# A change to a kernel

A Trainium2 kernel in raw Bass. Each change is traced through the code before it is run; then its result is given, and at the end why.

## The inputs

From the reference program:

~~~python
D_MODEL = 1024
BATCH = 1
SEQ = 512
DEPTH = 2
GRID_W = 64
CTX_LEN = 256
N_MIXERS = 2
N_FNET_LAYERS = (DEPTH + 1) // 2
N_RWKV_LAYERS = DEPTH // 2
N_VRES_LAYERS = N_RWKV_LAYERS - 1
FNET_GROUPS = 4
FNET_GROUP_DIM = D_MODEL // FNET_GROUPS
HEAD_SIZE = 64
N_HEADS = D_MODEL // HEAD_SIZE
D_DECAY_LORA = 64
D_AAA_LORA = 64
D_MV_LORA = 32
D_GATE_LORA = 128
N_DIRS = 2
N_EXPERTS = 16
D_EXPERT = 1024
CAPACITY_FACTOR = 2
NORM_EPS = 1e-6
LNX_EPS = 64e-5
HEAD_DIM = 64
N_GROUP_HEADS = 4
GROUP_WIDTH = N_GROUP_HEADS * HEAD_DIM
MIX_WIDTH = 4 * GROUP_WIDTH
MLA_Q_RANK = 256
MLA_KV_RANK = 128
MLA_NOPE = 64
MLA_ROPE = 32
MLA_V = 64
SWA_KV_HEADS = 2
SWA_WINDOW = 128
IDX_HEADS = 8
IDX_DIM = 32
DSA_TOPK = 256
FOX_HEADS = 4
D_FF = 4 * D_MODEL
ROPE_THETA = 10000.0
Q_BLOCK = 128
EPS = 1e-6
IN_WIDTH = sum(IN_SPLITS)
_drawn_inputs = setup_inputs
def setup_inputs(seed=0):
    out = dict(first_inputs(seed))
    for name, value in second_inputs(seed + 1).items():
        if name != "x":
            out[name + "_2"] = value
    return out
def setup_inputs(seed=0):
    import zlib
    import numpy as np
    out = dict(_drawn_inputs(seed))
    spreads = {}
    factors = {'ada_b': 3.033,
     'fnet_bo': 7.535,
     'rw_w1': 3.38,
     'rw_w2': 3.361,
     'rw_lnx_b': 8.0,
     'mla_q_norm_2': 8.0,
     'mla_kv_norm_2': 5.794,
     'swa_sinks_2': 8.0,
     'fox_b_f_2': 3.88}
    for name, (base, spread) in spreads.items():
        noise = np.random.default_rng([zlib.crc32(name.encode()), seed]).standard_normal(out[name].shape)
        drawn = base * np.exp(spread * noise) if base else spread * noise
        out[name] = __import__('jax').numpy.asarray(drawn.astype(out[name].dtype))
    for name, factor in factors.items():
        out[name] = (out[name] * factor).astype(out[name].dtype)
    return out
~~~

## The kernel

This version passes the check below. Parts that the changes do not touch are left out, as marked.

~~~python
# ... lines 1 to 6 stand in the diff
KT = D // 128
NX, NC = 512, 256
NE = 16
CAPX, CAPC = 2 * NX // NE, 2 * NC // NE
FILL = CAPX + CAPC
HALF = 512
# ... lines 13 to 17 left out
CH, GC = 64, 4
NCH, NCX = (NX + NC) // CH, NX // CH
# ... lines 20 to 26 left out
for _name, _w in [("c", 16), ("ada_b", 96), ("norm_g", 32), ("fnet_bo", 8), ("final_g", 8), ("mix", 48),
                  ("rwp", 81), ("router", 256), ("layer2", 54), ("final2", 8)]:
# ... lines 29 to 33 left out
for _name, _w in [("ident", 128), ("ones", 128), ("headones", 128), ("iota_row", CAPX), ("rows", 6),
                  ("chunk", 780), ("level", 12 * CH), ("strict", 2 * CH), ("incl", 2 * CH),
                   ("eye2", CH)]:
# ... lines 37 to 41 left out
for _name, _w in [("cos64", 512), ("sin64", 512), ("cos32", 512), ("sin32", 512), ("rot64", 128), ("rot32", 128),
                  ("causal", 896), ("hide", 256), ("upto", 896)]:
# ... lines 44 to 48 left out
for _name, _w in [("C", 2 * 129), ("S", 2 * 128), ("cx", 2 * 257), ("cc", 129), ("sx", 2 * 255), ("sc", 127), ("alt", 386), ("w128", 1024)]:
# ... lines 50 to 57 left out
}
RK_PE, RK_DVE, RK_ACT, RK_POOL = [], [], [], []
for _d in range(2):
    _a = 1 - _d
# ... lines 62 to 73 stand in the diff
    RK_PE += [("bk", _a, 2), ("am", _a, 2), ("ar", _d, 2), ("bc", _d, 2), ("y", _d, 2)]
    RK_DVE += [("pp",)] if _d else []
# ... lines 76 to 118 stand in the diff
        RK_FREE[_name] = {_b: [(_e, _s, _was - _before) for _e, _s in _steps] for _b in RK_READ[_name] if _b in _last
                          for _was, _steps in [_last[_b]]}
        for _b, _steps in RK_READ[_name].items():
            _last[_b] = (_before, _steps)
# ... lines 123 to 125 left out
ATTENTION = [(_v, _i) for _v in VARIANTS for _i in range(NX // 128)]
# ... lines 127 to 146 left out
for _u in range(len(ATTENTION)):
    _more = _u + 1 < len(ATTENTION)
# ... lines 149 to 155 left out
TURNED = ["cqi0", "cqi1", "cki", "akr", "bk", "bq0", "qr0", "qr1", "bq1", "cq0", "cq1", "ck0", "ck1"]
AT_BANK, AT_FREE = {}, {}
_read = {}
for _j, _name in enumerate(AT_PE):
    _k = _name[0]
    _b = {"L": _name[-1], "T": 4 + _name[-1] % 2 if _k == "T" else 0, "A": 6, "OT": 7}.get(_k, _j % 8)
    _by = {"L": ("act", "exp"), "T": ("act", "pt"), "A": ("dve", "ev"), "OT": ("act", "ot"), "rot": ("dve", "r")}.get(_k, ("act", _k)) + _name[1:]
    if _k == "x" and _name[1] in TURNED:
        _by = ("dve", "u") + _name[1:]
    if _name in (("uq", 2), ("uq", 3)):
        _by = ("dve", "u", TURNED[4 + _name[1]])
    if _k == "ss":
        _by = ("act", "root")
# ... lines 169 to 174 left out
    def next(self, *name):
        at = place_in(self.order, name)
        n, self.last = at - self.last, at
        assert n > 0, name
        return n
    def one(self, *name):
        n = self.next(*name)
        assert n == 1, name
        return n
# ... lines 184 to 206 left out
EX_BANK = {
# ... lines 208 to 232 left out
        self.bank, self.width = 0, 8
# ... lines 234 to 237 left out
    def next(self, name):
        self.t[name].n += 1
        return self.t[name].at()
    def first_bank(self):
        self.bank = 0
# ... lines 243 to 279 left out
def build(nc, slabs_d, vecs_d, tabs1_d, tabs2_d, aux_d, lora_d, x_d, ctx_d, out_d, kv_d):
# ... lines 281 to 284 left out
    stack = ExitStack()
    with stack:
        def sb(name, shape):
            return stack.enter_context(nc.sbuf_tensor(name, shape, f32))
        def sem(name):
            return stack.enter_context(nc.semaphore(name))
        ring = [sb(f"ring{s}", [128, KT, HALF]) for s in range(RING)]
        resx, resc = sb("resx", [128, KT, NX]), sb("resc", [128, KT, NC])
        hx, hc = sb("hx", [128, KT, NX]), sb("hc", [128, KT, NC])
        vecs, tabs1 = sb("vecs_sb", [128, NVEC]), sb("tabs1_sb", [128, NTAB1])
        mod = sb("mod", [128, 2, 6, KT, 2])
        mods = mod[:, :, :, :, :].rearrange("p l j k c -> p (l j k) c")
# ... lines 297 to 303 stand in the diff
        kv_staged, kv_stored, k_loaded, v_loaded, g_loaded = (sem(n) for n in ("kv_staged", "kv_stored", "k_loaded", "v_loaded", "g_loaded"))
        ex_filled, ex_drained, ex_drained_act = (sem(n) for n in ("ex_filled", "ex_drained", "ex_drained_act"))
        norm_dve, norm_act, norm_pe, norm_pool = (sem(n) for n in ("norm_dve", "norm_act", "norm_pe", "norm_pool"))
# ... lines 307 to 313 left out
        class K:
            wrong = set()
            banks = P
# ... lines 317 to 369 left out
        aff = aff_wide[:, :, 0:NE]
# ... lines 371 to 386 left out
        index = stack.enter_context(nc.sbuf_tensor("index", [128, 2], mybir.dt.uint32))
# ... lines 388 to 419 left out
        sqs, o = cut(work, o, NX), o + NX
# ... lines 421 to 424 left out
        lnx, o = cut(work, o, 2), o + 2
# ... lines 426 to 429 left out
        NT, MT = [], []
# ... lines 431 to 433 left out
        T = MT
        bd, o = cut(work, o, 768), o + 768
        kd, o = cut(work, o, 768), o + 768
# ... lines 437 to 439 left out
        Ex, o = cut(work, o, NX), o + NX
        XX, o = cut(work, o, 2, NCH, CH), o + 2 * 768
        NL, o = cut(work, o, NCH, CH), o + 768
        WU, o = cut(work, o, NCH, 2 * CH), o + 2 * 768
        Vt, o = cut(work, o, NCH, CH), o + 768
        kn, o = cut(work, o, 768), o + 768
        ksum, o = cut(work, o, NX), o + NX
        ksr, o = cut(work, o, NX), o + NX
        bonus, o = cut(work, o, NX), o + NX
        assert o <= rw0 + 2 * KT * 768 + 3 * 768, o
        X, XT = XX[:, 0, :, :], XX[:, 1, :, :]
# ... lines 451 to 460 left out
        ar = [cut(ring_b, at, NCH, 2 * CH) for at in (0, 1536)]
        E3 = ring_b[:, 3072:3840]
        Z = [Zs[:, d * CH:(d + 1) * CH] for d in range(2)]
        ETd, ETa = ([ETs[:, (2 * q + d) * NCH:(2 * q + d + 1) * NCH] for d in range(2)] for q in range(2))
        At, Bc, Rt = [], [], []
# ... lines 466 to 469 left out
        eye2 = tab("eye2")
# ... lines 471 to 531 left out
        OT = hx
# ... lines 533 to 575 left out
        CHUNKED = "p (c n) -> p c n"
        def rk_done(engine, p, *name):
            order = {"pe": RK_PE, "dve": RK_DVE, "act": RK_ACT, "pool": RK_POOL}[engine]
            return {"pe": rk_pe, "dve": rk_dve, "act": rk_act, "pool": rk_pool}[engine], rk_count(order, p, name)
        def rk_bank(*name):
            return P[list(RK_READ[name])[0]]
        block = stack.enter_context(nc.Block())
        @block.sync
        def _(sp):
# ... lines 585 to 597 left out
            def experts(l, first, apart):
                ahead = RING if l == 0 else 2 * RING
                others = {1: ("act", "g0"), 3: ("dve", "hid0"), 5: ("act", "g1"), 7: ("dve", "hid1"), 10: ("dve", "ys0"), 11: ("dve", "ys1")}
                def pair(i, last=False):
                    by_pe = 0
                    for q in range(12):
                        if q in others:
                            engine, step = others[q]
# ... lines 606 to 667 left out
        def _(pe):
# ... lines 669 to 723 left out
            def late_slab(n):
                pe.wait_ge(slab_loaded[me.slot()], me.landed())
                w = me.next_slab()
                bank, q = (P[5], n) if n < 4 else (P[6], n - 4) if n < 6 else (P[5], n - 6) if n < 10 else (P[4], n - 10)
# ... lines 728 to 822 left out
            def moe(l, ctx):
# ... lines 824 to 889 left out
                with me.loop("expert_ctx" if ctx else "expert", NE // 2) as i:
                    def bank(name):
                        b, engine, step, before = EX_BANK[ctx][name]
# ... lines 893 to 1040 left out
                    if k < KT - 1:
                        m.then_inc(mix_used, 1)
                if what != "r":
                    pe.drain().then_inc(slab_used, 1)
# ... lines 1045 to 1060 stand in the diff
                    if last:
                        pe.wait_ge(*rk_done(engine, p + last[0], *order[last[1] - 1]))
                pe.sem_inc(pe_steps)
                return [P[b] for b in RK_READ[name]]
            def chunks(b):
                return range(GC * b, GC * b + GC)
            def first_levels(p, d, *groups):
                for b in groups:
# ... lines 1069 to 1071 left out
                    m.then_inc(rk_pe, rk.one("x0", d, b))
            def turned_values(p):
                pe.wait_ge(v_loaded, p * 16 + 16)
                for h, cc in enumerate((range(0, 8), range(8, NCH))):
# ... lines 1076 to 1078 left out
                    m.then_inc(rk_pe, rk.one("vt", h))
            def lora_products(p, d):
                if d == 0:
                    pe.wait_ge(k_loaded, p * 32 + 64)
                for h, (at, n) in enumerate(((NC, NX), (0, NC))):
                    outw, outa = banks(p, "pre", d, h)
                    pe.matmul(outw[:, 0:n], wa2[two[d], 0:128], HW[two[d], at:at + n], start=True, stop=True)
                    pe.matmul(outa[:, 0:n], wa2[two[1 - d], 128:256], HA[two[1 - d], at:at + n], start=True, stop=True).then_inc(rk_pe, rk.next("pre", d, h))
            def key_sums(p):
                for h, (at, n) in enumerate(((0, NC), (NC, NX))):
                    out, = banks(p, "kn", h, after=[("act", 0, "kq")])
                    mm(out[:, 0:n], headones, kn[:, at:at + n], 0, 1).then_inc(rk_pe, rk.next("kn", h))
            def head_sums(p, name, x, engine, step):
                out, = banks(p, name, after=[(engine, 0) + step])
                mm(out[:, :], headones, x, 0, 1).then_inc(rk_pe, rk.next(name))
            def gate_product(p):
                pe.wait_ge(g_loaded, p * 16 + 16)
                out, = banks(p, "gate", after=[("act", 0, "var")])
                mm(out[:, :], g2p, HG, 0, 1).then_inc(rk_pe, rk.next("gate"))
            def values_in(p, d):
                for b in range(3):
                    out, = banks(p, "mv", d, b, after=[("act", 0, "vt", 1), ("dve", 1 - d, "mt", d, b)])
# ... lines 1101 to 1127 stand in the diff
                for name, src in (("sb", bd), ("sk", kd)):
                    out, = banks(p, name, d, b, after=[("dve", 0, "kds", d)])
                    for q, c in enumerate(chunks(b)):
                        m = heads2(out[:, q * 128:q * 128 + n], src[:, c * CH:(c + 1) * CH], ar[d][:, c, 0:n])
                    m.then_inc(rk_pe, rk.next(name, d, b))
            def turned_keys(p, d, b):
                out, = banks(p, "bk", d, b)
                for q, c in enumerate(chunks(b)):
                    for h, src in enumerate((bd, kd)):
                        m = turn2(out[:, q * 128 + h * CH:q * 128 + (h + 1) * CH], src[:, c * CH:(c + 1) * CH])
                m.then_inc(rk_pe, rk.next("bk", d, b))
                out, = banks(p, "am", d, b)
                for q, c in enumerate(chunks(b)):
# ... lines 1141 to 1147 stand in the diff
            def chunk_matrices(p, d, b):
                out, = banks(p, "ar", d, b, after=[("act", 0, "wu", d, b)] + [("pool", 1 - d, "qm", d, b)] * (b > 0))
                for q, c in enumerate(chunks(b)):
                    m = heads2(out[:, q * 128:q * 128 + CH], WU[:, c, 0:CH], BK[d][:, c, 0:CH])
                    if b:
                        m = heads2(out[:, q * 128 + CH:(q + 1) * 128], WU[:, c, 0:CH], QB[d][:, c - GC, :])
                m.then_inc(rk_pe, rk.one("ar", d, b))
# ... lines 1155 to 1158 left out
                m.then_inc(rk_pe, rk.one("bc", d, b))
                if b:
                    out, = banks(p, "y", d, b)
                    for q, c in enumerate(chunks(b)):
                        heads2(out[:, q * CH:(q + 1) * CH], WU[:, c, CH:128], QB[d][:, c - GC, :], 0, 2)
                        m = heads2(out[:, q * CH:(q + 1) * CH], Vt[:, c, :], QK[d][:, c - GC, :], 1, 2)
                    m.then_inc(rk_pe, rk.one("y", d, b))
            lora_products(-1, 0)
            key_sums(-1)
            for b in range(3):
# ... lines 1169 to 1174 stand in the diff
                    if d == 0:
                        turned_values(p)
                    first_levels(p, d, 0)
                    lora_products(p, a)
                    first_levels(p, d, 1, 2)
# ... lines 1180 to 1196 stand in the diff
                    scores(p, a, 1)
                    inverse_times(p, d, 1)
                    inverse_times(p, d, 2)
                    if d == 0:
                        head_sums(p, "mean", Y, "dve", ("yf", 1))
# ... lines 1202 to 1208 left out
            pe.wait_ge(*rk_done("dve", KT - 1, *RK_DVE[-1]))
            pe.wait_ge(*rk_done("act", KT - 1, *RK_ACT[-1]))
# ... lines 1211 to 1215 left out
            pe.wait_ge(*rk_done("dve", KT, "res"))
# ... lines 1217 to 1235 left out
            with me.loop("layer", 2) as l:
# ... lines 1237 to 1268 left out
                def logits(u, pair):
# ... lines 1270 to 1272 left out
                    outs = []
# ... lines 1274 to 1295 left out
                def times_values(u, h):
# ... lines 1297 to 1300 left out
                    vt, vc = values(v, h)
# ... lines 1302 to 1479 left out
        def _(act):
# ... lines 1481 to 1600 left out
            ONE = lambda z, n=GC: z.rearrange(CHUNKED, c=n)
            def copied(p, dst, src, *name):
                act.wait_ge(*rk_done("pe", p, *({"nt": "sb"}.get(name[0], name[0]),) + name[1:]))
                act.activation(dst, src, ACT.Copy).then_inc(rk_act, rk.next(*name))
# ... lines 1605 to 1607 left out
            def squared_keys(p):
                act.wait_ge(k_loaded, p * 32 + 64)
                act.activation(kn, ktile, ACT.Square, scale=pp[:, 4:5]).then_inc(rk_act, rk.next("kq"))
            def sigmoids(p, d):
                act.wait_ge(*(rk_done("dve", p, "pp") if d == 0 else rk_done("dve", p - 1, "kds", 0)))
                for h, (names, lo, hi) in enumerate(((("pw", "pa"), GC, NCH), (("pwc", "pac"), 0, GC))):
                    n = (hi - lo) * CH
                    act.wait_ge(*rk_done("pe", p, "pre", d, h))
# ... lines 1616 to 1621 stand in the diff
                act.wait_ge(*rk_done("pe", p, *name))
                act.activation(dst, bank, ACT.Ln, bias=bias, scale=scale).then_inc(rk_act, rk.next(*name))
            def key_logs(p):
                logs(p, kn[:, 0:NC], rk_bank("kn", 0)[:, 0:NC], eps[:, 0:1], 1.0, "kn", 0)
                logs(p, kn[:, NC:768], rk_bank("kn", 1)[:, :], eps[:, 0:1], 1.0, "kn", 1)
            def key_roots(p):
                act.wait_ge(*rk_done("act", p, "kn", 1))
                act.activation(kn, kn, ACT.Exp, scale=-0.5).then_inc(rk_act, rk.next("kr"))
            def variance_logs(p):
                logs(p, sqs, rk_bank("var")[:, :], eps[:, 1:2], 1.0 / CH, "var")
            def variance_roots(p):
                act.wait_ge(*rk_done("act", p, "var"))
                act.activation(sqs, sqs, ACT.Exp, scale=-0.5).then_inc(rk_act, rk.next("rs"))
            def squares(p):
                act.wait_ge(*rk_done("dve", p, "cen"))
                act.activation(sqs, Yc, ACT.Square).then_inc(rk_act, rk.next("sq"))
            def affine(p):
                act.wait_ge(*rk_done("dve", p, "yn"))
                act.activation(Yc, Yc, ACT.Identity, bias=lnx[:, 1:2], scale=lnx[:, 0:1]).then_inc(rk_act, rk.next("aff"))
            def decays(p, d):
                act.wait_ge(*rk_done("dve", p, "scan", d))
# ... lines 1643 to 1646 left out
                act.activation(E3.rearrange(CHUNKED, c=NCH), incl, ACT.Exp, scale=-DECAY).then_inc(rk_act, rk.next("exps", d))
            def score_copy(p, d, b):
                if b:
                    act.wait_ge(*rk_done("pe", p, "sb", d, b))
                    act.activation(QB[d][:, GC * b - GC:GC * b, :], ONE(rk_bank("sb", d, b)[:, :])[:, :, CH:128], ACT.Copy)
                copied(p, NT[d][:, GC * b:GC * b + GC, :], ONE(rk_bank("sb", d, b)[:, :])[:, :, 0:CH], "nt", d, b)
            def key_copies(p, d, b):
                copied(p, BK[d][:, GC * b:GC * b + GC, :], ONE(rk_bank("bk", d, b)[:, :]), "bk", d, b)
# ... lines 1655 to 1663 stand in the diff
                score_copy(-1, 0, b)
                key_copies(-1, 0, b)
            assert rk.rest() == 0
            for p in range(KT):
                for d in range(2):
                    a = 1 - d
                    if d == 0:
                        turned_values(p)
                    sigmoids(p, a)
                    if d == 1:
# ... lines 1674 to 1685 stand in the diff
                            decays(p, a)
                        if l == 3 and d == 1:
                            affine(p)
# ... lines 1689 to 1714 left out
            with me.loop("layer", 2) as l:
# ... lines 1716 to 1720 left out
                def copied(dst, src, *name, scale=1.0):
                    act.wait_ge(*at_done("pe", l, *name))
                    act.activation(dst, src, ACT.Copy, scale=scale).then_inc(at_act, ak.one(*name))
# ... lines 1724 to 1831 left out
        def _(v):
# ... lines 1833 to 1845 left out
            def bc(x, *shape):
                return x.to_broadcast(list(shape))
# ... lines 1848 to 1934 left out
            def moe(l, ctx):
# ... lines 1936 to 1957 left out
                af, am = aff[:, 0:tiles, :], amax[:, 0:tiles]
# ... lines 1959 to 2109 left out
            def r_of(slot):
                return Rx[:, bass.ds(slot, 1), :].rearrange("p a b -> p (a b)")
            def parameters(p):
# ... lines 2113 to 2116 left out
                v.tensor_scalar(column(9), column(5), -1.0, 1.0, ALU.mult, ALU.add).then_inc(rk_dve, rk.next("pp"))
            def totals(p, d):
                v.wait_ge(*rk_done("act", p - 1 if d == 0 else p, "exps", d))
                v.tensor_copy(ETd[d], ETa[d]).then_inc(rk_dve, rk.one("et", d))
            def first_levels(p, d):
                for b in range(3):
                    v.wait_ge(*rk_done("pe", p, "x0", d, b))
# ... lines 2124 to 2136 stand in the diff
                    c = CHAIN[d][j]
                    v.scalar_tensor_tensor(Z[d], rk_bank("z", d, j)[:, 0:CH], ETd[d][:, c:c + 1], Bc[d][:, c, :], ALU.mult, ALU.add).then_inc(rk_dve, rk.next("z", d, j))
                else:
                    v.tensor_tensor(Y, Y, P[7][:, :], ALU.add).then_inc(rk_dve, rk.next("yf", d))
            def scan(p, d):
                v.wait_ge(*rk_done("act", p, "pac", d))
# ... lines 2143 to 2146 left out
                m.then_inc(rk_dve, rk.next("scan", d))
            def normed_keys(p):
                v.wait_ge(*rk_done("act", p, "kr"))
                v.scalar_tensor_tensor(kn, ktile, column(4), kn, ALU.mult, ALU.mult).then_inc(rk_dve, rk.next("kkn"))
            def raw_keys(p, d):
                v.wait_ge(*rk_done("act", p, "ka", d))
# ... lines 2153 to 2171 stand in the diff
                cs_, xb = slice(GC * b, GC * b + GC), slice(GC * b - GC, GC * b)
                incl_d = bc(tab("incl")[:, d * CH:(d + 1) * CH].unsqueeze(1), 128, GC, CH)
                v.wait_ge(*rk_done("pe", p, "sk", d, b))
                p3 = rk_bank("sk", d, b)[:, :].rearrange(CHUNKED, c=GC)
                if b:
                    v.tensor_tensor(QK[d][:, xb, :], p3[:, :, CH:128], incl_d, ALU.mult)
                v.tensor_tensor(MT[d][:, cs_, :], p3[:, :, 0:CH], bc(tab("strict")[:, d * CH:(d + 1) * CH].unsqueeze(1), 128, GC, CH), ALU.mult).then_inc(rk_dve, rk.next("mt", d, b))
            def centred(p):
                v.wait_ge(*rk_done("pe", p, "mean"))
                v.scalar_tensor_tensor(Yc, rk_bank("mean")[:, :], -1.0 / CH, Y, ALU.mult, ALU.add).then_inc(rk_dve, rk.next("cen"))
            def normed(p):
                v.wait_ge(*rk_done("act", p, "rs"))
                v.tensor_tensor(Yc, Yc, sqs, ALU.mult).then_inc(rk_dve, rk.next("yn"))
            def with_bonus(p):
                v.wait_ge(*rk_done("act", p, "aff"))
                v.tensor_tensor(Yc, Yc, bonus, ALU.add).then_inc(rk_dve, rk.next("res1"))
            def gated(p):
                v.wait_ge(*rk_done("pe", p, "gate"))
                v.wait_ge(*rk_done("dve", p, "res1"))
                v.tensor_tensor(r_of(p), Yc, rk_bank("gate")[:, :], ALU.mult).then_inc(rk_dve, rk.next("res"))
            def bonuses(p):
                v.wait_ge(*rk_done("pe", p, "bonus"))
                v.tensor_tensor(bonus, rk_bank("bonus")[:, :], vtile[:, NC:768], ALU.mult).then_inc(rk_dve, rk.one("bonus"))
            def chunk_matrices(p, d, b):
                cs_, xb = slice(GC * b, GC * b + GC), slice(GC * b - GC, GC * b)
# ... lines 2197 to 2200 left out
                v.tensor_tensor(At[d][:, cs_, :], p3[:, :, 0:CH], bc(eye2.unsqueeze(1), 128, GC, CH), ALU.add).then_inc(rk_dve, rk.one("ar", d, b))
                v.wait_ge(*rk_done("pe", p, "bc", d, b))
                p3 = rk_bank("bc", d, b)[:, 0:256].rearrange(CHUNKED, c=GC)
                v.tensor_tensor(Bc[d][:, cs_, :], p3, bc(ETd[d][:, cs_].unsqueeze(2), 128, GC, CH), ALU.mult).then_inc(rk_dve, rk.one("bc", d, b))
                if b:
# ... lines 2206 to 2208 left out
                    if d == 0:
                        v.tensor_copy(y, p2).then_inc(rk_dve, rk.one("y", d, b))
                    else:
                        v.tensor_tensor(y, y, p2, ALU.add).then_inc(rk_dve, rk.one("y", d, b))
            def first_state(p, d):
                v.wait_ge(*rk_done("dve", p, "bc", d, 2))
                v.tensor_copy(Z[d], Bc[d][:, CHAIN[d][0], :]).then_inc(rk_dve, rk.one("zi", d))
# ... lines 2216 to 2219 left out
            v.memset(eps[:, 1:2], 64e-5)
            v.drain()
            parameters(-1)
# ... lines 2223 to 2229 stand in the diff
            v.drain().then_inc(rk_dve, rk.rest())
            for p in range(KT):
                for d in range(2):
                    a = 1 - d
                    if d == 1:
# ... lines 2235 to 2267 stand in the diff
                    masked_scores(p, a, 2)
                    chunk_matrices(p, d, 1)
                    chunk_matrices(p, d, 2)
# ... lines 2271 to 2487 left out
        def _(pool):
# ... lines 2489 to 2528 left out
            def masked_scores(p, d, b):
                xb = slice(GC * b - GC, GC * b)
                pool.wait_ge(*rk_done("act", p, "nt", d, b))
                pool.tensor_tensor(QB[d][:, xb, :], QB[d][:, xb, :], tab("incl")[:, d * CH:(d + 1) * CH].unsqueeze(1).to_broadcast([128, GC, CH]),
                                   ALU.mult).then_inc(rk_pool, rk.next("qm", d, b))
# ... lines 2534 to 2538 left out
            for p in range(KT):
                for d in range(2):
                    for l in range(6):
                        mask = levels[:, d, l, :].unsqueeze(1).to_broadcast([128, GC, CH])
                        for b in range(3):
                            cs_ = slice(GC * b, GC * b + GC)
                            before = p - 1 if d == 0 else p
                            if l == 0:
                                pool.wait_ge(*rk_done("act", before, "wu", 1 - d, b))
                                pool.wait_ge(*rk_done("act", before, "nt", d, b))
# ... lines 2549 to 2555 stand in the diff
                                m = pool.tensor_tensor(XT[:, cs_, :], NL[:, cs_, :], eye2.unsqueeze(1).to_broadcast([128, GC, CH]), ALU.add)
                            m.then_inc(rk_pool, rk.one("nl", d, l, b))
                    masked_scores(p, 1 - d, 1)
                    masked_scores(p, 1 - d, 2)
# ... lines 2560 to 2641 left out
    for name, T, at in (("x", 512, 0), ("c", 256, 257)):
# ... lines 2643 to 2701 left out
    (acq, ackv, akr, bq, bk, bv, cq, ck, cv, cqi, cki, cw, dq, dk, dv, df) = cols
# ... lines 2703 to 2759 left out
~~~

## The check

Each version is built for the chip and then run in the instruction-level simulator with its race detector on. The run must end, and the outputs must be finite and agree with the reference within bounds. A version can fail by a data race, a semaphore race, a deadlock, NaN or inf, wrong values, a read of memory that it has not written, or a refusal by the build. The simulator fills memory that was never written with NaN and refuses most reads of bytes that still belong to an earlier tile.

## Change 1, to the kernel above

~~~diff
--- before.py
+++ after.py
@@ -1,6 +1,7 @@
 import concourse.bass as bass
 from concourse import mybir
 from contextlib import ExitStack, contextmanager
+import itertools
 import math
 import numpy as np
 D = 1024
@@ -62,12 +63,12 @@
     _z = [("z", _a, _j) for _j in range(1, 12)]
     RK_PE += [("vt", 0), ("vt", 1)] if _d == 0 else []
     RK_PE += [("x0", _d, 0), ("pre", _a, 0), ("pre", _a, 1), ("x0", _d, 1), ("x0", _d, 2)]
-    RK_PE += [("mv", _d, _b) for _b in range(3)] + [("kn", 0), ("kn", 1)] * _d
+    RK_PE += [("mv", _d, _b) for _b in range(3)] + [("kn", 0), ("kn", 1), ("var",)] * _d
     for _l in range(1, 6):
-        RK_PE += [("T", _d, _l, _b) for _b in range(3)]
-        for _b in range(3):
-            RK_PE += [("XX", _d, _l, _b)] + [_z.pop(0) for _ in range(min(1, len(_z)))]
-        RK_PE += {1: [("var",), ("bonus",)], 2: [("gate",)]}.get(_l, []) * _d
+        RK_PE += [("T", _d, _l, 0), ("T", _d, _l, 1)] + [_z.pop(0) for _ in range(min(1, len(_z)))] + [("T", _d, _l, 2)]
+        RK_PE += [("XX", _d, _l, 0)] + [_z.pop(0) for _ in range(min(1, len(_z)))] + [("XX", _d, _l, 1), ("XX", _d, _l, 2)]
+        RK_PE += [_z.pop(0) for _ in range(min(1, len(_z)))]
+        RK_PE += [("gate",), ("bonus",)] * (_d == 1 and _l == 4)
     RK_PE += [("sb", _a, 0), ("sk", _a, 0), ("wu", _d, 0), ("bk", _a, 0), ("am", _a, 0), ("sb", _a, 1), ("sk", _a, 1)]
     RK_PE += [("wu", _d, 1), ("wu", _d, 2)] + ([] if _d else [("mean",)]) + [("bk", _a, 1), ("am", _a, 1)]
     RK_PE += [("ar", _d, 0), ("bc", _d, 0), ("sb", _a, 2), ("sk", _a, 2), ("ar", _d, 1), ("bc", _d, 1), ("y", _d, 1)]
@@ -76,43 +77,48 @@
     RK_DVE += [("et", _d)] + [("x0", _d, _b) for _b in range(3)]
     _z = [("z", _a, _j) for _j in range(1, 11)] + [("yf", _a)]
     for _l in range(1, 6):
-        for _b in range(3):
-            RK_DVE += [("XX", _d, _l, _b)] + [_z.pop(0) for _ in range(min(1, len(_z)))]
-        RK_DVE += {1: [("scan", _a)] + [("kkn",)] * _d, 2: [("kdk", _a), ("bdk", _a), ("ksm", _a)] + [("yn",)] * _d,
-                   3: [("ara", _a), ("arr", _a)],
-                   4: [("bds", _a), ("kds", _a)] + ([("res1",), ("lnx",)] if _d else [("ksr",)]),
-                   5: [("res",), ("bonus",)] * _d + [("mt", _a, 0)]}[_l]
-    RK_DVE += [("mt", _a, 1)] + ([] if _d else [("cen",)]) + [("ar", _d, 0), ("bc", _d, 0), ("mt", _a, 2)]
+        _more = {1: [[("scan", _a)], [("kkn",)] * _d], 2: [[("kdk", _a), ("bdk", _a)], [("ksm", _a)] + [("yn",)] * _d],
+                 3: [[("ara", _a)], [("arr", _a)]], 4: [[("bds", _a)], [("kds", _a)] + ([("res1",), ("lnx",)] if _d else [("ksr",)])], 5: [[], []]}[_l]
+        RK_DVE += [("T", _d, _l, 0), ("T", _d, _l, 1)] + [_z.pop(0) for _ in range(min(1, len(_z)))] + [("T", _d, _l, 2)]
+        RK_DVE += [_z.pop(0) for _ in range(min(1, len(_z)))] + _more[0] + [_z.pop(0) for _ in range(min(1, len(_z)))] + _more[1]
+    RK_DVE += [("mt", _a, 0)]
+    RK_DVE += [("mt", _a, 1)] + ([("res",), ("bonus",)] if _d else [("cen",)]) + [("ar", _d, 0), ("bc", _d, 0), ("mt", _a, 2)]
     RK_DVE += [("ar", _d, 1), ("bc", _d, 1), ("y", _d, 1), ("ar", _d, 2), ("bc", _d, 2), ("y", _d, 2), ("zi", _d)]
     RK_ACT += [] if _d else [("vt", 0), ("vt", 1)]
-    RK_ACT += [("pw", _a), ("pa", _a), ("pwc", _a), ("pac", _a), ("ka", _a)] + [("kq",)] * _d
-    RK_ACT += [("mv", _d, _b) for _b in range(3)]
+    RK_ACT += [("pw", _a), ("pa", _a), ("pwc", _a), ("pac", _a)] + [("kq",)] * _d
+    RK_ACT += [("mv", _d, _b) for _b in range(3)] + [("kn", 0), ("kn", 1), ("var",)] * _d
     for _l in range(1, 6):
-        RK_ACT += [("T", _d, _l, _b) for _b in range(3)]
-        RK_ACT += {1: [("kn", 0), ("kn", 1), ("var",), ("kr",), ("rs",)] * _d, 2: [("exps", _a)], 3: [("aff",)] * _d}.get(_l, [])
+        RK_ACT += [("XX", _d, _l, _b) for _b in range(3)]
+        RK_ACT += {1: [("ka", _a)] + [("kr",), ("rs",)] * _d, 2: [("exps", _a)], 3: [("aff",)] * _d}.get(_l, [])
     RK_ACT += [("nt", _a, 0), ("wu", _d, 0), ("bk", _a, 0), ("am", _a, 0), ("nt", _a, 1), ("wu", _d, 1), ("wu", _d, 2)]
     RK_ACT += [("bk", _a, 1), ("am", _a, 1)] + ([] if _d else [("sq",)]) + [("nt", _a, 2), ("bk", _a, 2), ("am", _a, 2)]
     RK_POOL += [("nl", _d, _l, _b) for _l in range(6) for _b in range(3)] + [("qm", _a, 1), ("qm", _a, 2)]
 RK_READ = {}
-_xx, _t, _a4 = 0, 0, 0
+_a4 = 0
 for _name in RK_PE:
     _k, _rest = _name[0], _name[1:]
     if _k == "pre":
         RK_READ[_name] = {(4, 2)[_rest[1]]: [("act", (("pw", "pwc")[_rest[1]], _rest[0]))],
                           (5, 3)[_rest[1]]: [("act", (("pa", "pac")[_rest[1]], _rest[0]))]}
-    elif _k in ("x0", "XX", "ar", "bc", "y"):
-        RK_READ[_name] = {_xx % 2: [("dve", _name)]}
-        _xx += 1
-    elif _k in ("mv", "T", "wu"):
-        RK_READ[_name] = {2 + _t % 2: [("act", _name)]}
-        _t += 1
+    elif _k == "XX" and _rest[1] < 5:
+        _pair = 4 * ((3 * _rest[1] + _rest[2] + 1) % 2)
+        RK_READ[_name] = {_pair: [("act", _name)], _pair + 1: [("act", _name)]}
     elif _k == "z":
-        RK_READ[_name] = {6: [("dve", _name)]} if _rest[1] < 11 else {7: [("dve", ("yf", _rest[0]))]}
+        RK_READ[_name] = {6: [("dve", _name)]} if _rest[1] < 11 else {}
+        if _rest[1] == GC:
+            RK_READ[_name][7] = [("dve", ("yf", _rest[0]))]
+    elif _k in ("sb", "sk", "bk", "am"):
+        RK_READ[_name] = {4 + _a4 % 2: [("dve", ("mt",) + _rest)] if _k == "sk" else [("act", ("nt" if _k == "sb" else _k,) + _rest)]}
+        _a4 += 1
+    elif _k == "T":
+        RK_READ[_name] = {2 + (3 * _rest[1] + _rest[2]) % 2: [("dve", _name)]}
+    elif _k in ("x0", "XX", "mv", "wu", "ar", "bc", "y"):
+        _bank = {"x0": (0, 1, 0), "XX": (4, 1, 0), "mv": (2, 3, 2), "wu": (2, 3, 2), "ar": (0, 0, 1), "bc": (1, 1, 0), "y": (None, 0, 1)}[_k][_rest[-1]]
+        RK_READ[_name] = {_bank: [("act" if _k in ("XX", "mv", "wu") else "dve", _name)]}
     else:
-        RK_READ[_name] = {4 + _a4 % 2: {
-            "sb": [("act", ("nt",) + _rest)], "sk": [("dve", ("mt",) + _rest)],
-            "mean": [("dve", ("cen",))], "gate": [("dve", ("res",))], "bonus": [("dve", ("bonus",))]}.get(_k, [("act", _name)])}
-        _a4 += 1
+        _bank, _by = {"vt": ((4, 5)[(_rest or (0,))[0]], ("act", _name)), "kn": ((4, 5)[(_rest or (0,))[0]], ("act", _name)), "var": (7, ("act", _name)),
+                      "mean": (7, ("dve", ("cen",))), "gate": (7, ("dve", ("res",))), "bonus": (6, ("dve", _name))}[_k]
+        RK_READ[_name] = {_bank: [_by]}
 RK_FREE, _last = {}, {}
 for _before in (1, 0):
     for _name in RK_PE:
@@ -297,7 +303,8 @@
         cell = sb("cell", [1, 1])[:, :]
         tiny = sb("tiny", [128, 1])[:, :]
         work = sb("work", [128, WORK])
-        P = [stack.enter_context(nc.psum_tensor(f"bank{i}", [128, 512], f32)) for i in range(8)]
+        PB = stack.enter_context(nc.psum_tensor("bank", [128, 8, 512], f32))
+        P = [PB[:, i, :] for i in range(8)]
         slab_loaded = [sem(f"slab_loaded{s}") for s in range(2 * RING)]
         at_pe, at_dve, at_act, pe_steps = (sem(n) for n in ("at_pe", "at_dve", "at_act", "pe_steps"))
         rk_pe, rk_dve, rk_act, rk_pool = (sem(n) for n in ("rk_pe", "rk_dve", "rk_act", "rk_pool"))
@@ -1045,16 +1052,16 @@
             pe.wait_ge(mix_drained, results)
             two = (slice(0, 64), slice(64, 128))
             rk = Steps(RK_PE)
-            def heads2(out, lhsT, rhs, k=0, n=1):
-                for r in two:
-                    m = pe.matmul(out[r], lhsT[r], rhs[r], start=(k == 0), stop=(k == n - 1))
+            def heads2(out, lhsT, rhs, k=0, n=1, across=False):
+                for r, other in (two, two[::-1]):
+                    m = pe.matmul(out[other if across else r], lhsT[r], rhs[r], start=(k == 0), stop=(k == n - 1))
                 return m
             def turn2(out, in_):
                 return heads2(out, in_, eye2)
             def banks(p, *name, after=()):
                 front, back = isinstance(p, int) and p < 0, isinstance(p, int) and p == KT
                 freed = [(engine, before) + step for steps in RK_FREE[name].values() for engine, step, before in steps
-                         if not (front and (step[0] in ("bonus", "res") or engine == "act" and step in RK_ACT[:RK_ACT.index(("pw", 0))])) and not (back and step[0] != "z")]
+                         if not (front and (step[0] in ("bonus", "res", "XX") or engine == "act" and step in RK_ACT[:RK_ACT.index(("pw", 0))])) and not (back and step[0] != "z")]
                 for engine in ("dve", "act", "pool"):
                     order = {"dve": RK_DVE, "act": RK_ACT, "pool": RK_POOL}[engine]
                     last = max(((-step[1], place_in(order, step[2:])) for step in list(after) + freed if step[0] == engine), default=None)
@@ -1101,27 +1108,26 @@
                     for q, c in enumerate(chunks(b)):
                         m = heads2(out[:, q * CH:(q + 1) * CH], MT[d][:, c, :], Vt[:, c, :])
                     m.then_inc(rk_pe, rk.one("mv", d, b))
-            def level_t(p, d, l):
-                for b in range(3):
-                    out, = banks(p, "T", d, l, b, after=[("pool", 0, "nl", d, l, b), ("dve", 0, "XX", d, l - 1, b) if l > 1 else ("dve", 0, "x0", d, b)])
-                    for q, c in enumerate(chunks(b)):
-                        m = heads2(out[:, q * CH:(q + 1) * CH], NL[:, c, :], X[:, c, :])
-                    m.then_inc(rk_pe, rk.one("T", d, l, b))
+            def level_t(p, d, l, b):
+                out, = banks(p, "T", d, l, b, after=[("pool", 0, "nl", d, l, b), ("act", 0, "XX", d, l - 1, b) if l > 1 else ("dve", 0, "x0", d, b)])
+                for q, c in enumerate(chunks(b)):
+                    m = heads2(out[:, q * CH:(q + 1) * CH], NL[:, c, :], X[:, c, :], across=l > 1)
+                m.then_inc(rk_pe, rk.one("T", d, l, b))
             def level_x(p, d, l, b):
-                out, = banks(p, "XX", d, l, b, after=[("act", 0, "T", d, l, b)])
+                outs = banks(p, "XX", d, l, b, after=[("dve", 0, "T", d, l, b)])
                 for q, c in enumerate(chunks(b)):
                     if l < 5:
-                        heads2(out[:, q * CH:(q + 1) * CH], XT[:, c, :], T[d][:, c, :])
-                    m = heads2(out[:, 256 + q * CH:256 + (q + 1) * CH], T[d][:, c, :], XT[:, c, :])
+                        heads2(outs[0][:, q * CH:(q + 1) * CH], XT[:, c, :], T[d][:, c, :], across=l > 1)
+                    m = heads2(outs[-1][:, q * CH:(q + 1) * CH], T[d][:, c, :], XT[:, c, :], across=l in (1, 5))
                 m.then_inc(rk_pe, rk.one("XX", d, l, b))
             def chain(p, d, j):
                 c = CHAIN[d][j]
-                out, = banks(p, "z", d, j, after=[("dve", d, "zi", d) if j == 1 else ("dve", 0, "z", d, j - 1)]
+                out = banks(p, "z", d, j, after=[("dve", d, "zi", d) if j == 1 else ("dve", 0, "z", d, j - 1)]
                              + [("dve", d, "yf", 1 - d)] * (j == GC))
                 if c >= GC:
                     m = heads2(P[7][:, CH * (c - GC):CH * (c - GC + 1)], Z[d], Rt[d][:, c - GC, :])
                 if j < NCH - 1:
-                    m = heads2(out[:, 0:CH], At[d][:, c, :], Z[d])
+                    m = heads2(out[0][:, 0:CH], At[d][:, c, :], Z[d])
                 m.then_inc(rk_pe, rk.next("z", d, j))
             def scores(p, d, b):
                 n = 2 * CH if b else CH
@@ -1141,7 +1147,7 @@
                     m = turn2(out[:, q * CH:(q + 1) * CH], ar[d][:, c, 0:CH])
                 m.then_inc(rk_pe, rk.next("am", d, b))
             def inverse_times(p, d, b):
-                out, = banks(p, "wu", d, b, after=[("dve", 0, "XX", d, 5, b), ("act", 0, "mv", d, b)])
+                out, = banks(p, "wu", d, b, after=[("act", 0, "XX", d, 5, b), ("act", 0, "mv", d, b)])
                 for q, c in enumerate(chunks(b)):
                     m = heads2(out[:, q * 128:(q + 1) * 128], XT[:, c, :], AM[d][:, c, :])
                 m.then_inc(rk_pe, rk.one("wu", d, b))
@@ -1169,6 +1175,8 @@
                 scores(-1, 0, b)
                 turned_keys(-1, 0, b)
             pe.drain().then_inc(rk_pe, rk.rest())
+            pe.wait_ge(*rk_done("act", -1, *RK_ACT[-1]))
+            pe.wait_ge(*rk_done("dve", -1, *RK_DVE[-1]))
             for p in range(KT):
                 for d in range(2):
                     a = 1 - d
@@ -1180,17 +1188,24 @@
                     values_in(p, d)
                     if d == 1:
                         key_sums(p)
+                        head_sums(p, "var", sqs, "act", ("sq",))
+                    steps = iter(range(1, NCH))
                     for l in range(1, 6):
-                        level_t(p, d, l)
-                        for b in range(3):
-                            level_x(p, d, l, b)
-                            if 3 * l + b < NCH + 2:
-                                chain(p, a, 3 * l + b - 2)
-                        if (d, l) == (1, 1):
-                            head_sums(p, "var", sqs, "act", ("sq",))
+                        level_t(p, d, l, 0)
+                        level_t(p, d, l, 1)
+                        for j in itertools.islice(steps, 1):
+                            chain(p, a, j)
+                        level_t(p, d, l, 2)
+                        level_x(p, d, l, 0)
+                        for j in itertools.islice(steps, 1):
+                            chain(p, a, j)
+                        level_x(p, d, l, 1)
+                        level_x(p, d, l, 2)
+                        for j in itertools.islice(steps, 1):
+                            chain(p, a, j)
+                        if (d, l) == (1, 4):
+                            gate_product(p)
                             head_sums(p, "bonus", ksr, "dve", ("ksr",))
-                        if (d, l) == (1, 2):
-                            gate_product(p)
                     scores(p, a, 0)
                     inverse_times(p, d, 0)
                     turned_keys(p, a, 0)
@@ -1616,6 +1631,7 @@
                     bw, ba = (P[b] for b in RK_READ["pre", d, h])
                     act.activation(lw65[:, lo:hi, 1:65], bw[:, 0:n].rearrange(CHUNKED, c=hi - lo), ACT.Sigmoid, bias=pp[:, d:d + 1]).then_inc(rk_act, rk.next(names[0], d))
                     act.activation(bd[:, lo * CH:hi * CH], ba[:, 0:n], ACT.Sigmoid, bias=pp[:, 2 + d:3 + d]).then_inc(rk_act, rk.next(names[1], d))
+            def key_factors(p, d):
                 act.wait_ge(*rk_done("act", p, "pac", d))
                 act.activation(kd, bd, ACT.Identity, bias=pp[:, 9:10], scale=pp[:, 5:6]).then_inc(rk_act, rk.next("ka", d))
             def logs(p, dst, bank, bias, scale, *name):
@@ -1655,9 +1671,17 @@
                 copied(p, AM[d][:, GC * b:GC * b + GC, 0:CH], ONE(rk_bank("am", d, b)[:, 0:256]), "am", d, b)
             def inverse_copy(p, d, b):
                 copied(p, WU[:, GC * b:GC * b + GC, :], ONE(rk_bank("wu", d, b)[:, :]), "wu", d, b)
+            def level_copy(p, d, l, b):
+                cs_ = slice(GC * b, GC * b + GC)
+                if l < 5:
+                    pair = list(RK_READ["XX", d, l, b])[0]
+                    copied(p, XX[:, :, cs_, :], PB[:, pair:pair + 2, 0:256].rearrange("p x (c n) -> p x c n", c=GC), "XX", d, l, b)
+                else:
+                    copied(p, XT[:, cs_, :], ONE(rk_bank("XX", d, l, b)[:, 0:256]), "XX", d, l, b)
             sigmoids(-1, 0)
             squared_keys(-1)
             key_logs(-1)
+            key_factors(-1, 0)
             key_roots(-1)
             decays(-1, 0)
             for b in range(3):
@@ -1674,12 +1698,16 @@
                         squared_keys(p)
                     for b in range(3):
                         copied(p, AM[d][:, GC * b:GC * b + GC, CH:128], ONE(rk_bank("mv", d, b)[:, 0:256]), "mv", d, b)
+                    if d == 1:
+                        act.preload_act_table_set("natural_log_exp_and_others")
+                        key_logs(p)
+                        variance_logs(p)
                     for l in range(1, 6):
                         for b in range(3):
-                            copied(p, T[d][:, GC * b:GC * b + GC, :], ONE(rk_bank("T", d, l, b)[:, 0:256]), "T", d, l, b)
+                            level_copy(p, d, l, b)
+                        if l == 1:
+                            key_factors(p, a)
                         if l == 1 and d == 1:
-                            key_logs(p)
-                            variance_logs(p)
                             key_roots(p)
                             variance_roots(p)
                         if l == 2:
@@ -2124,13 +2152,9 @@
                     v.tensor_tensor(X[:, GC * b:GC * b + GC, :], rk_bank("x0", d, b)[:, 0:256].rearrange(CHUNKED, c=GC),
                                     bc(eye2.unsqueeze(1), 128, GC, CH), ALU.add).then_inc(rk_dve, rk.one("x0", d, b))
             def level(p, d, l, b):
-                v.wait_ge(*rk_done("pe", p, "XX", d, l, b))
-                p4 = rk_bank("XX", d, l, b)[:, :].rearrange("p (x c n) -> p x c n", x=2, c=GC)
-                cs_ = slice(GC * b, GC * b + GC)
-                if l < 5:
-                    v.tensor_tensor(XX[:, :, cs_, :], XX[:, :, cs_, :], p4, ALU.add).then_inc(rk_dve, rk.one("XX", d, l, b))
-                else:
-                    v.tensor_tensor(XT[:, cs_, :], XT[:, cs_, :], p4[:, 1, :, :], ALU.add).then_inc(rk_dve, rk.one("XX", d, l, b))
+                v.wait_ge(*rk_done("pe", p, "T", d, l, b))
+                v.tensor_tensor(T[d][:, GC * b:GC * b + GC, :], rk_bank("T", d, l, b)[:, 0:256].rearrange(CHUNKED, c=GC),
+                                bc(eye2.unsqueeze(1), 128, GC, CH), ALU.add).then_inc(rk_dve, rk.one("T", d, l, b))
             def chain(p, d, j):
                 v.wait_ge(*rk_done("pe", p, "z", d, j))
                 if j < NCH - 1:
@@ -2153,19 +2177,22 @@
                 v.tensor_tensor(kd, kd, ktile, ALU.mult).then_inc(rk_dve, rk.next("kdk", d))
                 v.wait_ge(*rk_done("dve", p if d == 0 else p - 1, "kkn"))
                 v.tensor_tensor(bd, bd, kn, ALU.mult).then_inc(rk_dve, rk.one("bdk", d))
+            def keys_summed(p, d):
                 v.wait_ge(*rk_done("dve", p, "kdk", d))
                 if d == 0:
-                    v.tensor_copy(ksum, kd[:, NC:768]).then_inc(rk_dve, rk.one("ksm", d))
+                    v.tensor_copy(ksum, kd[:, NC:768]).then_inc(rk_dve, rk.next("ksm", d))
                 else:
-                    v.tensor_tensor(ksum, ksum, kd[:, NC:768], ALU.add).then_inc(rk_dve, rk.one("ksm", d))
-            def decayed_queries(p, d):
+                    v.tensor_tensor(ksum, ksum, kd[:, NC:768], ALU.add).then_inc(rk_dve, rk.next("ksm", d))
+            def decayed_sums(p, d):
                 v.wait_ge(*rk_done("act", p, "exps", d))
                 v.scalar_tensor_tensor(ar[d][:, :, 0:CH], kn.rearrange(CHUNKED, c=NCH), -1.0, lw65[:, :, 1:65], ALU.mult, ALU.mult).then_inc(rk_dve, rk.next("ara", d))
-                v.tensor_tensor(ar[d][:, GC:NCH, CH:128], r_of(p + 2 if d == 0 else p + 1).rearrange(CHUNKED, c=NCX), Ex.rearrange(CHUNKED, c=NCX), ALU.mult).then_inc(rk_dve, rk.one("arr", d))
-            def decayed_keys(p, d):
+            def decayed_queries(p, d):
+                v.tensor_tensor(ar[d][:, GC:NCH, CH:128], r_of(p + 2 if d == 0 else p + 1).rearrange(CHUNKED, c=NCX), Ex.rearrange(CHUNKED, c=NCX), ALU.mult).then_inc(rk_dve, rk.next("arr", d))
+            def decayed_bs(p, d):
                 v.wait_ge(*rk_done("dve", p, "ksm", d))
                 v.tensor_tensor(bd, bd, E3, ALU.mult).then_inc(rk_dve, rk.next("bds", d))
-                v.tensor_tensor(kd, kd, E3, ALU.mult).then_inc(rk_dve, rk.one("kds", d))
+            def decayed_keys(p, d):
+                v.tensor_tensor(kd, kd, E3, ALU.mult).then_inc(rk_dve, rk.next("kds", d))
             def weighted_keys(p):
                 v.scalar_tensor_tensor(ksr, ksum, column(6), r_of(p + 1), ALU.mult, ALU.mult).then_inc(rk_dve, rk.one("ksr"))
             def masked_scores(p, d, b):
@@ -2223,7 +2250,10 @@
             scan(-1, 0)
             normed_keys(-1)
             raw_keys(-1, 0)
+            keys_summed(-1, 0)
+            decayed_sums(-1, 0)
             decayed_queries(-1, 0)
+            decayed_bs(-1, 0)
             decayed_keys(-1, 0)
             for b in range(3):
                 masked_scores(-1, 0, b)
@@ -2235,33 +2265,45 @@
                         parameters(p)
                     totals(p, d)
                     first_levels(p, d)
+                    steps = iter(range(1, NCH))
                     for l in range(1, 6):
-                        for b in range(3):
-                            level(p, d, l, b)
-                            if 3 * l + b < NCH + 2:
-                                chain(p, a, 3 * l + b - 2)
+                        level(p, d, l, 0)
+                        level(p, d, l, 1)
+                        for j in itertools.islice(steps, 1):
+                            chain(p, a, j)
+                        level(p, d, l, 2)
+                        for j in itertools.islice(steps, 1):
+                            chain(p, a, j)
                         if l == 1:
                             scan(p, a)
-                            if d == 1:
-                                normed_keys(p)
-                        if l == 2:
+                        elif l == 2:
                             raw_keys(p, a)
+                        elif l == 3:
+                            decayed_sums(p, a)
+                        elif l == 4:
+                            decayed_bs(p, a)
+                        for j in itertools.islice(steps, 1):
+                            chain(p, a, j)
+                        if l == 1 and d == 1:
+                            normed_keys(p)
+                        elif l == 2:
+                            keys_summed(p, a)
                             if d == 1:
                                 normed(p)
-                        if l == 3:
+                        elif l == 3:
                             decayed_queries(p, a)
-                        if l == 4:
+                        elif l == 4:
                             decayed_keys(p, a)
                             if d == 1:
                                 with_bonus(p)
                                 v.tensor_copy(lnx, lnxn).then_inc(rk_dve, rk.one("lnx"))
                             else:
                                 weighted_keys(p)
+                    masked_scores(p, a, 0)
+                    masked_scores(p, a, 1)
                     if d == 1:
                         gated(p)
                         bonuses(p)
-                    masked_scores(p, a, 0)
-                    masked_scores(p, a, 1)
                     if d == 0:
                         centred(p)
                     chunk_matrices(p, d, 0)
@@ -2549,7 +2591,7 @@
                             elif l == 1:
                                 pool.wait_ge(*rk_done("dve", p, "x0", d, b))
                             else:
-                                pool.wait_ge(*rk_done("act", p, "T", d, l - 1, b))
+                                pool.wait_ge(*rk_done("dve", p, "T", d, l - 1, b))
                             m = pool.tensor_tensor(NL[:, cs_, :], NT[d][:, cs_, :], mask, ALU.mult)
                             if l == 0:
                                 pool.drain()
~~~

### Trace

1. Hunks in order.
 - Imports: `itertools` is added.
 - Tables: RK_PE, RK_DVE and RK_ACT are reordered. Now T is read by DVE and XX by ACT. RK_READ gets fixed banks.
 - PSUM: eight tensors become `PB` [128, 8, 512], with `P[i] = PB[:, i, :]`.
 - PE: `heads2` gains `across`, `banks` also drops XX freeing in the front, `level_t` is per b, `level_x` writes a bank pair, and `chain` uses `out[0]`. `inverse_times` waits on ACT. Two waits follow the front, and the p loop is reordered.
 - ACT: `key_factors` is split off, `level_copy` is new, the logs move up, and a table preload is added.
 - DVE: `level` writes T + eye2, the decayed and raw steps are split, and `gated` and `bonuses` move after mt 1.
 - Pool: its NL wait moves from act T to dve T.

2. Arithmetic. Before, X += XT.T·T and XT += T.T·XT. Now T' = T + I, so XT.T·T' = X + XT.T·T (since XT.T = X), and T'.T·XT = XT + T.T·XT. The starts agree: Pool writes XT = NL + eye2 and DVE writes X = x0 + eye2. Equal.

3. Do the halves come back in place with `across`?
 - l=1: T not across, so normal. X (`across=l > 1` false) normal. XT (`l in (1, 5)`) swapped.
 - l=2: NL and X are both normal, T across gives swapped. X contracts swapped XT with swapped T, across gives normal. XT from swapped T and swapped XT, not across, stays swapped.
 - l=3 and l=4 repeat this.
 - l=5: T swapped, XT across gives normal.
 `inverse_times` then pairs normal XT with normal AM. Closed.

4. Do row tiles meet in one bank and quadrant? The Trainium skill's PSUM page says writes from different row tiles of one tiling mode into one bank × quadrant collide when nothing orders them. In an across pair, rows 0-63 go to partitions 64-127 and rows 64-127 go to 0-63, so the quadrants differ. In `level_x` the two outputs for l<5 have unequal modes (l=1: straight, across; l=2..4: across, straight) but sit in `outs[0]` and `outs[-1]`, two banks. At l=5 only one mode writes. A mode change in a reused bank has the reader's wait between. No collision.

5. Banks. `_pair = 4 * ((3l + b + 1) % 2)`: XX(1,0) 0/1, (1,1) 4/5, (1,2) 0/1, (2,0) 4/5, ..., (4,1) 0/1, (4,2) 4/5; XX(5,·) = 4, 1, 0.
 - XX(1,0) frees from x0 2 (bank 0) and x0 1 (bank 1), both DVE.
 - T banks are 3, 2, 3 at l=1 and 2, 3, 2 at l=2. T(1,2) waits for dve T(1,0), which DVE does first.
 - wu 0 in bank 2 frees from T(5,1). sb 0 in 4 frees from XX(5,0), sk 0 in 5 from XX(4,2). ar 0 in 0 frees from XX(5,2), bc 0 in 1 from XX(5,1).
 RK_FREE is formed from the same table, so each wait names the true reader.

6. Banks 6 and 7. z1..z10 are in 6. z4 also claims 7 until yf, and z11 has an empty dict.
 - `banks` returns [] for z11, and `out[0]` is read only under `j < NCH - 1`. Safe.
 - In d=1: var (7), then z4 waits act var, then gate waits yf. Is yf issued before gate? Three chain steps per level: 1-3, 4-6, 7-9, then 10 and 11 in l=4. Gate comes after level 4. Yes.
 - bonus (6) frees from z10, and the next z1 frees from bonus.
 - d=0: z4 waits res, mean waits yf, and the next var waits cen.
 At p == KT non-z freeing is dropped, but mean has after yf, var has after sq (which follows cen), and gate has after act var. Covered.

7. Do the programs match the tables, given `one` asserts?
 - PE per level: T0 T1 z T2 XX0 z XX1 XX2 z; the code is the same, with gate then bonus at l=4, d=1.
 - DVE: T0 T1 z T2 z more0 z more1. l=2: kdk, bdk (`one`, adjacent), z, ksm (`next`), yn. l=4: z10, T2, yf, bds, then kds with ksr (`one`) or res1, lnx (`one`). Then mt 0, mt 1, res, bonus or cen, ar 0. Agrees.
 - ACT: pw pa pwc pac, kq, mv×3, kn 0, kn 1, var, XX(1,·), ka, kr, rs, exps after l=2, aff after l=3. Agrees.
 The front order kn 1, ka, kr, exps is ascending, and so is DVE's scan, kkn, kdk, bdk, ksm, ara, arr, bds, kds.

8. Front waits. kn 0 frees from pw, kn 1 from pa, both signalled. pre's banks 4, 5 were last bk 2 and am 2, and 2, 3 were last wu; all are ACT steps before ("pw", 0), hence dropped. sb 0 and sk 0 would free from XX, which is dropped. Is the real reader, key_logs, finished? `scores` waits for kds, which follows kkn, which waited for kr, which waited for act kn 1. Yes. The new waits ask for the last ACT step (am 0 2, signalled by key_copies) and the last DVE step, which `v.drain().then_inc(rk_dve, rk.rest())` reaches. Neither needs a later PE step.

9. Buffers.
 - T[d] aliases MT[d]. DVE writes T(1,b) after PE T(1,b), later on PE than mv. T(l,b) is rewritten after PE T(l,b), later than XX(l-1,b). The PSUM page has matmuls complete in program order.
 - X and XT: ACT waits PE XX(l,b), which read XT and follows the T that read X. PE T(l+1,b) waits act XX(l,b), and wu waits act XX(5,b). DVE x0 overwrites X after PE x0, which follows T(5,b) and so ACT's last X copy. Pool's XT write waits act wu.
 - NL: Pool's wait on dve T(l-1,b) implies PE T has read NL.

10. Could the moved `ka` meet a changed bd, kd or pp? DVE bdk comes after kdk, which waits for ka. PE readers of kd finished before pre. `parameters` for d=1 follows the d=0 kdk. Closed. arr has no wait of its own, but DVE waited on exps before ara, and kds follows the ksm wait before bds.

11. Cycle hunt. kkn (DVE, l=1) waits kr, behind ACT XX(1,2), behind PE XX(1,2), behind dve T(1,2), issued earlier. res1 waits aff, behind ACT XX(3,2), likewise satisfied. ACT var at d=1 waits PE var, which needs sq from phase d=0. mv precedes kn on both engines. No cycle.

12. Legality. The ACT copy reads [128, 2, 4, 64] over two banks and writes [128, 2, 4, 64] in fp32. The Trainium skill's errata page allows one instruction to read several PSUM banks. PB is 16 KiB per partition, all of PSUM. Each matmul stays in one bank. All of `P`'s printed uses are slices. `preload_act_table_set` is a builder call whose behaviour is not printed; the set has exp and ln.

13. Moved gate and bonus reads against the sync loads of g2p and vtile: those lines are left out and decide nothing here. Yc, sqs and lnx keep cen, sq, var, rs, yn, aff, res1, lnx, res in order.

14. Weighing: no printed line yields a fault. The riskiest new access is the two-bank ACT read with swapped halves, closed by `across=l in (1, 5)` and by RK_READ listing both banks. Residual risk lies in the unprinted sync waits and the preload call. The forecast is a pass.

Verdict before the run: it passes the check (chance of passing: 83 in 100).

### Result

The version passed the check. It also gave the right result on a Trainium2 chip.

## Why change 1 passed

A near version deadlocked:

~~~text
DeadlockException: Deadlock detected!
simulate(): machine quiescent with 40 timeline(s) still parked — deadlock:
  core 0 I-22023: parked on SemWait { wait: SyncWait { sync_type: semaphore, id: 110, ant_name: Some("rk_pe"), wait_mode: sem_ge_imm, wait_value: Some(243), wait_reg: None }, receive_overhead_ns: 8 }
  core 0 I-25801: parked on SemWait { wait: SyncWait { sync_type: semaphore, id: 110, ant_name: Some("rk_pe"), wait_mode: sem_ge_imm, wait_value: Some(244), wait_reg: None }, receive_overhead_ns: 7 }
[cut]
~~~

From that version to this one (the hunks that bear on the fault; 2 others are left out):

~~~diff
--- before.py
+++ after.py
@@ -86,9 +86,9 @@
     RK_DVE += [("ar", _d, 1), ("bc", _d, 1), ("y", _d, 1), ("ar", _d, 2), ("bc", _d, 2), ("y", _d, 2), ("zi", _d)]
     RK_ACT += [] if _d else [("vt", 0), ("vt", 1)]
-    RK_ACT += [("pw", _a), ("pa", _a), ("pwc", _a), ("pac", _a), ("ka", _a)] + [("kq",)] * _d
-    RK_ACT += [("mv", _d, _b) for _b in range(3)]
+    RK_ACT += [("pw", _a), ("pa", _a), ("pwc", _a), ("pac", _a)] + [("kq",)] * _d
+    RK_ACT += [("mv", _d, _b) for _b in range(3)] + [("kn", 0), ("kn", 1), ("var",)] * _d
     for _l in range(1, 6):
         RK_ACT += [("XX", _d, _l, _b) for _b in range(3)]
-        RK_ACT += {1: [("kn", 0), ("kn", 1), ("var",), ("kr",), ("rs",)] * _d, 2: [("exps", _a)], 3: [("aff",)] * _d}.get(_l, [])
+        RK_ACT += {1: [("ka", _a)] + [("kr",), ("rs",)] * _d, 2: [("exps", _a)], 3: [("aff",)] * _d}.get(_l, [])
     RK_ACT += [("nt", _a, 0), ("wu", _d, 0), ("bk", _a, 0), ("am", _a, 0), ("nt", _a, 1), ("wu", _d, 1), ("wu", _d, 2)]
     RK_ACT += [("bk", _a, 1), ("am", _a, 1)] + ([] if _d else [("sq",)]) + [("nt", _a, 2), ("bk", _a, 2), ("am", _a, 2)]
@@ -102,5 +102,5 @@
                           (5, 3)[_rest[1]]: [("act", (("pa", "pac")[_rest[1]], _rest[0]))]}
     elif _k == "XX" and _rest[1] < 5:
-        _pair = 4 * ((3 * _rest[1] + _rest[2]) % 2)
+        _pair = 4 * ((3 * _rest[1] + _rest[2] + 1) % 2)
         RK_READ[_name] = {_pair: [("act", _name)], _pair + 1: [("act", _name)]}
     elif _k == "z":
@@ -1697,10 +1699,14 @@
                     for b in range(3):
                         copied(p, AM[d][:, GC * b:GC * b + GC, CH:128], ONE(rk_bank("mv", d, b)[:, 0:256]), "mv", d, b)
+                    if d == 1:
+                        act.preload_act_table_set("natural_log_exp_and_others")
+                        key_logs(p)
+                        variance_logs(p)
                     for l in range(1, 6):
                         for b in range(3):
                             level_copy(p, d, l, b)
+                        if l == 1:
+                            key_factors(p, a)
                         if l == 1 and d == 1:
-                            key_logs(p)
-                            variance_logs(p)
                             key_roots(p)
                             variance_roots(p)
~~~

The tightest point is d = 1, level 1. `key_sums` writes banks 4 and 5, and those banks stay owned until ACT's `("kn", 0)` and `("kn", 1)` are done.

In the near version, `_pair = 4 * ((3 * _rest[1] + _rest[2]) % 2)` put XX(1,0) in banks 4 and 5. PE therefore waited in `banks` for ACT's kn steps. ACT issued `level_copy` for level 1 before `key_logs(p)`, so it waited for PE's XX(1,0).

The message fits. One pass of RK_PE is 152 steps, of which d = 0 has 75, so d = 1 of p = 0 starts at 228. XX(1,0) is 243 and the chain step after it is 244. The wait for 243 is likely ACT's copy and the wait for 244 DVE's second chain step. The message names no engines.

This version runs `key_logs(p)` and `variance_logs(p)` before the level loop, and RK_ACT agrees, so the kn readers need no XX. With the `+ 1`, XX(1,0) uses banks 0 and 1, freed by DVE's x0 steps, and XX(1,1) takes 4 and 5. The parity alone would not do: XX(1,1) would still wait for kn behind ACT's copy of XX(1,1) (not run). The rule comes from the code: a bank's release must not sit behind a wait on the product that needs the bank.

The trace in hindsight. The forecast was right, but its cycle hunt missed the tightest place. Step 5 listed XX(1,1) in banks 4/5 and gave no release for it at d = 1, which is kn 0 and kn 1. Step 11 tested kkn and res1 and closed with "mv precedes kn on both engines", which is true but does not cover kn against XX. Step 7 wrote the order that decides it, kn 0, kn 1, var before XX(1,·), without drawing the bank dependence. The result, in the simulator and on a chip, settles the doubts of steps 12 and 13 for these runs: the preload call, and the left-out loads behind the moved gate and bonus.

To carry over. When PSUM banks are reassigned or a product's reader moves to another engine, find the step that frees each bank and check that the freeing engine issues it before any wait on the product that needs that bank.
